# A change to a kernel

A Trainium2 kernel in raw Bass. Each change is traced through the code before it is run; then its result is given, and at the end why.

## The inputs

From the reference program:

~~~python
D_MODEL = 1024
BATCH = 1
SEQ = 1024
DEPTH = 2
CHUNK = 64
N_MIXERS = 2
EPS = 1e-6
SGU_BLOCK = 128
GMLP_HIDDEN = 2 * D_MODEL
SGU_GROUPS = 8
SGU_GROUP_DIM = GMLP_HIDDEN // SGU_GROUPS
N_HEADS = 16
HEAD_DIM = D_MODEL // N_HEADS
LEFT_CHUNKS = 8
BAND = (LEFT_CHUNKS + 1) * CHUNK
REL_MIN = -(CHUNK - 1)
REL_MAX = 128
N_REL = REL_MAX - REL_MIN + 1
D_FF = -(-(8 * D_MODEL) // (3 * 256)) * 256
N_A = (DEPTH + 1) // 2
N_B = DEPTH // 2
kernel_name = "hybrid_gmlp_chunkattn_trunk"
_drawn_inputs = setup_inputs
def setup_inputs(seed: int = 0) -> dict:
    key = jax.random.key(seed)
    ks = jax.random.split(key, 16)
    f32 = jnp.float32
    def nrm(k, shape, scale):
        return jax.random.normal(k, shape, f32) * scale
    return {
        "x": jax.random.normal(ks[0], (BATCH, SEQ, D_MODEL), f32),
        "norm_mix_g": 1.0 + nrm(ks[1], (DEPTH, D_MODEL), 0.05),
        "norm_ffn_g": 1.0 + nrm(ks[2], (DEPTH, D_MODEL), 0.05),
        "final_g": 1.0 + nrm(ks[3], (D_MODEL,), 0.05),
        "a_w_in": nrm(ks[4], (N_A, D_MODEL, 2 * GMLP_HIDDEN), D_MODEL ** -0.5),
        "a_v_gain": 1.0 + nrm(ks[5], (N_A, GMLP_HIDDEN), 0.05),
        "a_w_s": nrm(ks[6], (N_A, SGU_GROUPS, SGU_BLOCK, SGU_BLOCK), 0.5 * SGU_BLOCK ** -0.5),
        "a_b_s": 1.0 + nrm(ks[7], (N_A, SGU_GROUPS, SGU_BLOCK), 0.1),
        "a_w_out": nrm(ks[8], (N_A, GMLP_HIDDEN, D_MODEL), GMLP_HIDDEN ** -0.5),
        "b_w_qkv": nrm(ks[9], (N_B, D_MODEL, 3 * N_HEADS * HEAD_DIM), D_MODEL ** -0.5),
        "b_rel_bias": nrm(ks[10], (N_B, N_HEADS, N_REL), 0.5),
        "b_w_out": nrm(ks[11], (N_B, N_HEADS * HEAD_DIM, D_MODEL), (N_HEADS * HEAD_DIM) ** -0.5),
        "ffn_w_gate": nrm(ks[12], (DEPTH, D_MODEL, D_FF), D_MODEL ** -0.5),
        "ffn_w_up": nrm(ks[13], (DEPTH, D_MODEL, D_FF), D_MODEL ** -0.5),
        "ffn_w_down": nrm(ks[14], (DEPTH, D_FF, D_MODEL), D_FF ** -0.5),
    }
def setup_inputs(seed=0):
    import zlib
    import numpy as np
    out = dict(_drawn_inputs(seed))
    spreads = {}
    factors = {'a_v_gain': 4.039}
    for name, (base, spread) in spreads.items():
        noise = np.random.default_rng([zlib.crc32(name.encode()), seed]).standard_normal(out[name].shape)
        drawn = base * np.exp(spread * noise) if base else spread * noise
        out[name] = __import__('jax').numpy.asarray(drawn.astype(out[name].dtype))
    for name, factor in factors.items():
        out[name] = (out[name] * factor).astype(out[name].dtype)
    return out
~~~

## The kernel

This version passes the check below. Parts that the changes do not touch are left out, as marked.

~~~python
from contextlib import ExitStack
import concourse.bass as bass
from concourse import mybir
F32 = mybir.dt.float32
F32R = mybir.dt.float32r
ALU = mybir.AluOpType
ACT = mybir.ActivationFunctionType
P = 128
SEQ = 1024
D = 1024
KT = D // P
HALF = SEQ // 2
NH2 = SEQ // HALF
# ... lines 14 to 16 left out
GMLP = 2 * D
GROUPS = 8
GDIM = GMLP // GROUPS
# ... lines 20 to 24 left out
LEFT = 8 * CHUNK // P
WIN = (LEFT + 1) * P
N_REL = 192
SHIFT = P
# ... lines 29 to 45 left out
def ge(eng, sem, value):
    if isinstance(value, int) and value <= 0:
        return
    eng.wait_ge(sem, value)
# ... lines 50 to 54 left out
def trunk(nc, x_t, gains, v_gain, w_s_t, b_s, rel_rev, ident_d, w_units, out_t):
# ... lines 56 to 58 left out
    with ExitStack() as ctx:
        def sb(name, shape, dt=F32, at=ctx):
            return at.enter_context(nc.sbuf_tensor(name, shape, dt))
        def sem(name):
            return ctx.enter_context(nc.semaphore(name))
        bank = [ctx.enter_context(nc.psum_tensor(f"bank{i}", [P, 512], F32)) for i in range(4)]
        scores = ctx.enter_context(nc.psum_tensor("scores", [P, 1024], F32))
        probs_t = ctx.enter_context(nc.psum_tensor("probs_t", [P, 1024], F32))
# ... lines 67 to 74 left out
        with ExitStack() as n:
            acc = sb("acc", [P, HALF], F32, n)
            full = [sb(f"full{i}", [P, HALF], F32, n) for i in range(2)]
            rstd = [sb(f"rstd{h}", [P, HALF], F32, n) for h in range(NH2)]
        pt_hi, pt_lo = ([sb(f"pt_{name}0", [P, 2 * WIN // P, P], F32R)] for name in ("hi", "lo"))
        ones = sb("ones", [P, P])
        ident = sb("ident", [P, P])
        gain = sb("gain", [P, 5, KT])
        vgain = sb("vgain", [P, GMLP // P])
        eps = sb("eps", [P, 1])
# ... lines 85 to 100 stand in the diff
            ws_lo = sb("ws_lo", [P, P], F32R, a)
            bs = sb("bs", [P, P], F32, a)
        with ExitStack() as f:
            w_hi += [sb(f"w_hi{i}", [P, UNIT], F32R, f) for i in (4, 5)]
            w_lo += [sb(f"w_lo{i}", [P, UNIT], F32R, f) for i in (4, 5)]
            h_hi = sb("h_hi", [P, 2, SEQ], F32R, f)
            h_lo = sb("h_lo", [P, 2, SEQ], F32R, f)
        q2 = sb("q2", [P, 2, SEQ], F32R)
        k2_hi = sb("k2_hi", [P, 2, SEQ], F32R)
# ... lines 110 to 116 stand in the diff
        o_full = sb("o_full", [P, HALF])
        o_hi = sb("o_hi", [P, HALF], F32R)
        o_lo = sb("o_lo", [P, HALF], F32R)
        rel = v_raw[0][0:HEADS, :, :].rearrange("p t n -> p (t n)")[:, 0:N_REL]
        rel_pad = v_raw[1][0:HEADS, :, :].rearrange("p t n -> p (t n)")[:, 0:REV]
# ... lines 122 to 124 left out
        x_in = [[sem(f"x_in{h}_{k}") for k in range(KT)] for h in range(NH2)]
# ... lines 126 to 129 left out
        sq_done, acc_done, mean_done = sem("sq_done"), sem("acc_done"), sem("mean_done")
# ... lines 131 to 135 left out
        v_in = [sem(f"v_in{i}") for i in range(NH2)]
        ws_in, ws_masked, ws_hi_done, ws_lo_done = sem("ws_in"), sem("ws_masked"), sem("ws_hi_done"), sem("ws_lo_done")
        vs_hi, vs_lo = sem("vs_hi"), sem("vs_lo")
        mix_done = sem("mix_done")
        class Hidden:
            def __init__(self, name):
                self.mm = sem(name + "_mm")
# ... lines 143 to 148 left out
        hid = {"G": Hidden("g"), "F1": Hidden("f1"), "F2": Hidden("f2")}
        p_done, p_read = sem("p_done"), sem("p_read")
        p_hi = sem("p_hi")
        qk_done, biased, neg_done, exp_done = sem("qk_done"), sem("biased"), sem("neg_done"), sem("exp_done")
        inv_done, normed, t_done = sem("inv_done"), sem("normed"), sem("t_done")
        pt_hi_done, pt_lo_done, pv_done = sem("pt_hi_done"), sem("pt_lo_done"), sem("pv_done")
        o_hi_done, o_lo_done = sem("o_hi_done"), sem("o_lo_done")
        o_moved, o_added = sem("o_moved"), sem("o_added")
# ... lines 157 to 160 left out
        def r32(ap):
            return ap.bitcast(F32)
# ... lines 163 to 165 left out
        def x_final(eng, n, h, k):
# ... lines 167 to 169 left out
            elif before == "B":
                eng.wait_ge(p_read, p_number(PAIRS - 1, f"out{h}", k) + 1)
            else:
                its = GROUPS if before == "G" else CHUNKS
                eng.wait_ge(hid[before].added, 16 * (its - 1) + 8 * h + k + 1)
# ... lines 175 to 178 left out
        def mean_bank(n, h):
            return bank[4 + h] if NORMS[n] in ("load", "B") else bank[4 * h]
        def out_events(name, lo, hi):
            return [((name, n), n % 2) for n in range(lo, hi)]
        order = {-1: [(("q", 0), 2)]}
        for pair in range(PAIRS):
            order[pair] = [(("k", 0), 0), (("k", 1), 1), (("v", 0), 2), (("vt", 0), 1), (("v", 1), 0), (("vt", 1), 2)]
            if pair == 0:
                order[pair][:3] = [(("k", 0), 0), (("v", 0), 1), (("q first", 1), 2), (("k", 1), 1)]
# ... lines 188 to 194 stand in the diff
        number = {(pair, event): n for n, (pair, event, b) in enumerate(plan)}
        before = {(pair, event): max([m for m in range(n) if plan[m][2] == b], default=-1)
                  for n, (pair, event, b) in enumerate(plan)}
        bank_of = {(pair, event): bank[b] for pair, event, b in plan}
        P_BODY = len(order[1])
        def by_pair(table, it, event):
            if isinstance(it, int):
                return table[it, event]
            assert all(table[pair, event] == table[1, event] + (pair - 1) * P_BODY for pair in range(1, PAIRS - 1))
            return it * P_BODY + (table[1, event] - P_BODY)
        def p_number(it, what, i=0):
            return by_pair(number, it, (what, i))
        def p_bank(it, what, i=0):
# ... lines 208 to 215 stand in the diff
            return max(0, LEFT - step(s)[0]) * P
        def pt_tiles(pt, s):
            return pt[s // 2 % 2][:, s % 2 * (WIN // P) + window(s) // P:(s % 2 + 1) * (WIN // P), :]
        def flipped(ap):
            return ap.rearrange("p (t c) -> p t c", c=P)[:, :, ::-1]
        def tiled(ap):
            return ap.rearrange("p (t c) -> p t c", c=P)
        def rows_of(head):
            return slice(head * HD, (head + 1) * HD)
# ... lines 225 to 231 left out
        def _(sp):
# ... lines 233 to 242 left out
            sp.dma_start(ident[:, :], ident_d).then_inc(small_in, 16)
# ... lines 244 to 261 left out
            sp.wait_ge(y_out, 16 * NH2 * KT)
        @block.gpsimd
        def _(pool):
            def split(u, r, loads, slot):
                pool.wait_ge(raw_in[r], loads)
                pool.sem_inc(taken)
                pool.tensor_scalar(w_hi[slot][:, :], raw[r][:, :], 1.0, 1.0, ALU.mult, ALU.mult).then_inc(w_split, 1)
                pool.wait_ge(w_split, u * 2 + 1)
                pool.tensor_tensor(w_lo[slot][:, :], raw[r][:, :], r32(w_hi[slot][:, :]),
                                   ALU.subtract).then_inc(w_split, 1)
# ... lines 272 to 286 left out
            def used_g(it, s):
                if isinstance(it, int):
                    pool.wait_ge(v_done, CB * BLOCKS)
                elif s < 2:
                    pool.wait_ge(hid["G"].mm, it * 4 + (s - 1))
                else:
                    pool.wait_ge(hid["G"].down, it * 16)
            def used_f(name):
                def used(it, s):
                    if not isinstance(it, int):
                        if s < 4:
                            pool.wait_ge(hid[name].mm, it * 4 + (s // 2 - 1))
                        else:
                            pool.wait_ge(hid[name].down, it * 16)
                    elif name == "F1":
                        if s < 2:
                            pool.wait_ge(hid["G"].mm, 4 * GROUPS - 1 + s)
                        else:
                            pool.wait_ge(hid["G"].down, 16 * GROUPS)
                    else:
                        pool.wait_ge(p_done, p_number(PAIRS - 1, *[("out1p", 7), ("k", 1), ("v", 1), ("out1", 7)][min(s, 3)]) + 1)
                return used
            def used_b(it, s):
                if isinstance(it, int) and it == 0:
                    pool.wait_ge(hid["F1"].mm, 4 * CHUNKS - 1 + s // 2)
                elif isinstance(it, int):
                    last = [number[0, ("q first", 1)], number[0, ("k", 1)], number[0, ("v", 1)], number[0, ("q", 1)]][s]
                    pool.wait_ge(p_done, last + 1)
                else:
                    last = p_number(1, *[("out1p", 7), ("k", 1), ("v", 1), ("q", 1)][s])
                    pool.wait_ge(p_done, it * P_BODY + (last + 1 - 2 * P_BODY))
# ... lines 318 to 323 left out
            for h, tiles in ((0, range(KT)), (1, range(Y_DVE, KT))):
                pool.wait_ge(sq_done, 8 * (NH2 * 4 + h) + 8)
# ... lines 326 to 328 left out
                pool.wait_ge(rstd_done, 2 * (NH2 * 4 + h) + 2)
                for k in tiles:
                    scaled += 1
                    pool.wait_ge(y_gained, scaled)
                    pool.tensor_tensor(x[:, k, toks(h)], x[:, k, toks(h)], rstd[h][:, :], ALU.mult).then_inc(y_pool, 1)
        @block.tensor
        def _(pe):
            def product(out, lhs, rhs, start, stop, signal=None):
                (lh, ll), (rh, rl) = lhs, rhs
                pe.matmul(out, lh, rh, start=start, stop=False)
                pe.matmul(out, lh, rl, start=False, stop=False)
                last = pe.matmul(out, ll, rh, start=False, stop=stop)
                if signal is not None:
                    last.then_inc(signal, 1)
# ... lines 343 to 356 left out
            def mean(n, h):
                pe.wait_ge(acc_done, 7 * (NH2 * n + h) + 7)
# ... lines 359 to 417 left out
            def gmlp_event(it, h, f, s, hooks):
                def u(f):
                    pe.wait_ge(v_gelu, (CB - 1) * BLOCKS + 2 * f + 2)
                    project([bank[2 * f + 1][:, :]], f, it * 4 + (B_G + f), h, 0, None, hooks)
# ... lines 422 to 425 left out
                    u(0)
                    u(1)
                pe.wait_ge(vs_lo, it * 8 + (4 * h + 4))
# ... lines 429 to 435 stand in the diff
                    project([bank[2 * f][:, :], bank[2 * f + 1][:, :]], 2 * f, it * 6 + (u0 + 2 * f), h, norm, s.mm, hooks)
                return event
            def fill(it, what, i=0):
                ge(pe, p_read, by_pair(before, it, (what, i)) + 1)
                return p_bank(it, what, i)
            def part(it, what, h, k, unit, slot):
# ... lines 442 to 444 left out
                product(p_bank(it, what, h)[:, :], w(slot, k * P, (k + 1) * P), hn(k, toks(h)), k == 0, k == KT - 1,
                        p_done if k == KT - 1 else None)
# ... lines 447 to 451 left out
            def scores_of(it, s):
                i, head = step(s)
                if s == 0:
                    pe.wait_ge(p_read, p_number(it, "k", 1) + 1)
                    pe.wait_ge(k2_zero, 2)
                ge(pe, biased, it * 16 + s)
                off = window(s)
                tq = slice(i * P, (i + 1) * P)
                parts = ([(off, SPLIT)] if off < SPLIT else []) + [(max(off, SPLIT), WIN)]
                for at, to in parts:
                    tk = slice((i - LEFT) * P + at, (i - LEFT) * P + to)
                    out = scores[:, SHIFT + at:SHIFT + to]
                    pe.matmul(out, q2[:, head, tq], k2_hi[:, head, tk], start=True, stop=False)
                    mm = pe.matmul(out, q2[:, head, tq], k2_lo[:, head, tk], start=False, stop=True)
                mm.then_inc(qk_done, 1)
            def transpose_probs(it, s):
                i = step(s)[0]
# ... lines 469 to 475 stand in the diff
                pe.wait_ge(p_read, p_number(it, "vt", (i + 1) // 4) + 1)
                pe.wait_ge(pt_lo_done, it * 16 + (2 * c + 2))
                if c % 2 == 0:
                    ge(pe, o_added, it * 8 + c)
                both = [(key, 0, 2) for key in range(max(0, i - LEFT + 1), i + 1)]
                for key, q, n in both + ([(i - LEFT, 0, 1)] if i >= LEFT else []) + [(i + 1, 1, 1)]:
                    tiles = WIN // P
                    at = q * tiles + key - (i + q - LEFT)
                    cols = slice((2 * head + q) * P, (2 * head + q + n) * P)
                    out = bank[3][:, cols]
                    if n == 2:
                        out = tiled(out)
                    parts = [pt[c % 2][:, at:at + tiles:tiles - 1, :] if n == 2 else pt[c % 2][:, at, :]
                             for pt in (pt_hi, pt_lo)]
                    pe.matmul(out, v2[:, key, head, :], parts[0], start=head == 0 and key == both[0][0] and n == 2, stop=False)
                    mm = pe.matmul(out, v2[:, key, head, :], parts[1], start=False, stop=head == 1 and q == 1)
                    if q == 1:
                        mm.then_inc(pv_done, 1)
            def attention(it, first, last):
                u = it * 4 + B_B
                if first:
                    project([fill(-1, "q", 0)[:, :], fill(0, "k", 0)[:, :], fill(0, "v", 0)[:, :]], 0, u, 0, 2,
                            p_done, ((6, lambda: mean(2, 1)),), each=True)
                    project([fill(0, "q first", 1)[:, :], fill(0, "k", 1)[:, :]], 0, u, 1, 2, p_done, each=True)
                else:
                    for what, slot in (("k", 1), ("v", 2)):
# ... lines 502 to 512 stand in the diff
                        h = m // 2
                        pe.wait_ge(p_read, p_number(it, "v", h) + 1)
                        out = fill(it, "vt", h)
                        for t in range(4):
                            tr = pe.transpose(out[:, t * P:(t + 1) * P], atmp[h][:, t * P:(t + 1) * P], ident[:, :])
                        tr.then_inc(p_done, 1)
# ... lines 519 to 526 stand in the diff
                        if n == 0:
                            pe.wait_ge(w_split, (u + (3 if last else 4)) * 2 + 2)
                            pe.wait_ge(o_lo_done, it * 2 + 1)
                        out_product(it, "out0", n, 3 if last else 0)
                if not last:
# ... lines 532 to 551 left out
            pe.wait_ge(p_read, p_number(PAIRS - 1, "out0", 7) + 1)
            def ffn2(it, first, last):
                def hook():
                    mean(3, 1)
                def banks_free():
                    pe.wait_ge(p_read, p_number(PAIRS - 1, "out1", 7) + 1)
# ... lines 558 to 562 left out
        def _(act):
            def square(n, h, k):
                x_final(act, n, h, k)
                halves = NH2 * n + h
                if k == 0:
                    ge(act, mean_done, halves)
                    dst = sums(n, h)
                else:
                    ge(act, acc_done, 7 * halves + max(0, k - (1 if (n, h) == (3, 0) else 2)))
                    dst = square_buffer(n, h, k)
                act.activation(dst[:, :], x[:, k, toks(h)], ACT.Square).then_inc(sq_done, 1)
            def std(n, h):
                act.wait_ge(mean_done, NH2 * n + h + 1)
                act.activation(rstd[h][:, :], mean_bank(n, h)[:, :], ACT.Sqrt, bias=eps[:, 0:1]).then_inc(std_done, 1)
# ... lines 577 to 579 left out
            def hi_tiles(n, h, lo=0, hi=KT):
                for k in range(lo, hi if n < 4 else 0):
                    act.wait_ge(hn_full, 16 * n + 8 * h + k + 1)
                    act.activation(hn_hi[:, k, toks(h)], full[k % 2][:, :], ACT.Copy).then_inc(hn_hi_done, 1)
# ... lines 584 to 594 left out
            def v_block(it, first, last):
                for t in range(BLOCKS):
# ... lines 597 to 601 left out
                    act.activation(vst[r][:, :], bank[t][:, :], ACT.Gelu_apprx_tanh).then_inc(v_gelu, 1)
# ... lines 603 to 606 left out
            def load_v(g, h):
                cols = slice(g * GDIM, (g + 1) * GDIM) if isinstance(g, int) else bass.ds(g * GDIM, GDIM)
                act.dma_start(v_raw[h][:, :, :], v_scratch[4 * h:4 * h + 4, :, cols].rearrange("t p n -> p t n")
                              ).then_inc(v_in[h], 16)
# ... lines 611 to 615 left out
                    b_src = b_s[bass.ds(g, 1), :]
                act.dma_start(ws_raw[:, :], w_src).then_inc(ws_in, 16)
                act.dma_start(bs[:, :], b_src.broadcast_to([P, P])).then_inc(ws_in, 16)
            def hi_of_event(s, it, j, dst):
# ... lines 620 to 650 stand in the diff
                def one(it, first, last):
                    s = hid[name]
                    def event(j):
                        f = j % 2
                        act.wait_ge(s.mm, it * 4 + (j + 1))
                        act.activation(atmp[f][:, :], bank[2 * f][:, :], ACT.Silu).then_inc(s.act, 1)
                        hi_of_event(s, it, j, h_hi)
                    for j in range(4):
                        if last and j == 3:
                            last_half(n, lambda: event(3))
# ... lines 661 to 668 left out
            def p_hi_part(it, what, i, dst, src=None, scale=1.0):
                act.wait_ge(p_done, p_number(it, what, i) + 1)
                act.activation(dst, src if src is not None else p_bank(it, what, i)[:, :], ACT.Copy,
                               scale=scale).then_inc(p_hi, 1)
            def attention(it, first, last):
                def query_hi(it, h, name="q"):
                    act.wait_ge(p_done, p_number(it, name, h) + 1)
# ... lines 676 to 679 left out
                def key_hi(h):
                    act.wait_ge(p_done, p_number(it, "k", h) + 1)
# ... lines 682 to 686 left out
                def o_move(tiles):
                    act.wait_ge(pv_done, it * 8 + (2 * tiles + 2))
                    ge(act, o_added, it * 8 + 2 * tiles)
                    for head in range(2):
                        act.activation(o_side[rows_of(head), :], bank[3][rows_of(1 - head), head * 2 * P:(head + 1) * 2 * P],
                                       ACT.Copy).then_inc(o_moved, 1)
                if first:
                    load_bias(0)
                    query_hi(-1, 0)
                    key_hi(0)
                    hi_tiles(2, 1)
                    query_hi(0, 1, "q first")
# ... lines 699 to 732 stand in the diff
                    if m >= 12 and last:
                        square(3, 0, m - 12)
                if not last:
                    query_hi(it, 1)
                else:
                    squares(3, 0, 7)
                    std(3, 0)
                    hi_tiles(3, 0)
# ... lines 741 to 743 left out
            for h in range(NH2):
# ... lines 745 to 750 left out
            act.activation(rv[:, :], ssq[:, :], ACT.Sqrt, bias=eps[:, 0:1], scale=1.0 / GMLP).then_inc(rv_std, 1)
            for r in range(4):
                act.wait_ge(v_out[r], 2 * CB * 16)
            act.wait_ge(rel_out, 16)
            for h in range(NH2):
# ... lines 756 to 761 stand in the diff
            repeat(act, CHUNKS, ffn("F2", 4))
        @block.vector
        def _(dve):
            def add_squares(n, h, k):
                base = 7 * (NH2 * n + h)
                dve.wait_ge(sq_done, 8 * (NH2 * n + h) + k + 1)
                ge(dve, acc_done, base + k - 1)
                dve.tensor_tensor(sums(n, h)[:, :], sums(n, h)[:, :], square_buffer(n, h, k)[:, :],
                                  ALU.add).then_inc(acc_done, 1)
            def inverse(n, h, between=lambda: None):
                dve.wait_ge(std_done, NH2 * n + h + 1)
# ... lines 773 to 777 left out
                dve.wait_ge(rstd_done, 2 * (NH2 * n + h) + 2)
            def tile_full(n, h, k):
# ... lines 780 to 782 left out
                dve.scalar_tensor_tensor(full[k % 2][:, :], x[:, k, toks(h)], gain[:, n, k:k + 1], rstd[h][:, :],
                                         ALU.mult, ALU.mult).then_inc(hn_full, 1)
            def tile_lo(n, h, k):
                dve.wait_ge(hn_hi_done, 16 * n + 8 * h + k + 1)
                dve.tensor_tensor(hn_lo[:, k, toks(h)], full[k % 2][:, :], r32(hn_hi[:, k, toks(h)]),
                                  ALU.subtract).then_inc(hn_done, 1)
            def tiles(n, h):
# ... lines 790 to 830 left out
            def v_block(it, first, last):
                for t in range(BLOCKS):
# ... lines 833 to 836 left out
                    dve.tensor_tensor_reduce(mixed[:, :], vst[t % 4][:, :], vst[t % 4][:, :], 1.0, 0.0, ALU.mult,
                                             ALU.add, ssq_part[:, t:t + 1]).then_inc(v_ssq, 1)
                dve.wait_ge(v_ssq, it * 8 + 8)
                dve.tensor_tensor(ssq[:, :], ssq[:, :], ssq_part[:, :], ALU.add).then_inc(v_sum, 1)
            def split_product(s, it, j, lo, hi_part, in1, up):
                h, f = divmod(j, 2)
                ge(dve, s.lo, it * 4 + (j - 1))
                dve.tensor_tensor(full[f][:, :], up, in1, ALU.mult).then_inc(s.full, 1)
                dve.wait_ge(s.hi, it * 4 + (j + 1))
                dve.tensor_tensor(lo[:, f, toks(h)], full[f][:, :], r32(hi_part[:, f, toks(h)]),
                                  ALU.subtract).then_inc(s.lo, 1)
            def adds(s, it):
                def add(h, n):
                    d = 8 * h + n
                    dve.wait_ge(s.down, it * 16 + (d + 1))
                    dve.tensor_tensor(x[:, n, toks(h)], bank[4 + d % 4][:, :], x[:, n, toks(h)],
                                      ALU.add).then_inc(s.added, 1)
                return add
            def all_adds(s, it):
                add = adds(s, it)
# ... lines 857 to 862 stand in the diff
                dve.memset(ws_raw[CHUNK:P, 0:CHUNK], 0.0).then_inc(ws_masked, 1)
# ... lines 864 to 875 stand in the diff
                    dve.scalar_tensor_tensor(tiled(mixed[:, :]), tiled(bank[2 * f][:, :]), g_col,
                                             bs[:, None, :].broadcast_to([P, 4, P]), ALU.mult, ALU.add).then_inc(mix_done, 1)
# ... lines 878 to 890 stand in the diff
                    def event(j):
                        f = j % 2
                        dve.wait_ge(s.act, it * 4 + (j + 1))
                        split_product(s, it, j, h_lo, h_hi, atmp[f][:, :], bank[2 * f + 1][:, :])
                    for j in range(3):
                        event(j)
                        if first and j == 0:
                            dve.wait_ge(s.lo, 1)
                            tiles(n - 1, 1)
                            dve.wait_ge(hn_done, 16 * n)
                    if last:
                        last_half(s, it, n, adds(s, it), lambda: event(3))
                        if n == 4:
                            for k in range(Y_DVE):
                                dve.scalar_tensor_tensor(x[:, k, toks(1)], x[:, k, toks(1)], gain[:, 4, k:k + 1],
                                                         rstd[1][:, :], ALU.mult, ALU.mult).then_inc(y_full, 1)
# ... lines 907 to 910 left out
            def p_lo_part(it, what, i, number, dst, hi_part, src=None):
                src = src if src is not None else p_bank(it, what, i)[:, :]
                dve.wait_ge(p_hi, it * 6 + (2 + number))
                dve.tensor_tensor(dst, src, hi_part, ALU.subtract).then_inc(p_read, 1)
# ... lines 915 to 921 left out
            def mask_bias(it):
                dve.wait_ge(bias_in, (it + 1) * 16)
                dve.memset(bias[CHUNK:P, :, WIN - CHUNK:WIN], MASKED).then_inc(bias_masked, 1)
                dve.memset(bias[0:CHUNK, :, 0:CHUNK], MASKED).then_inc(bias_masked, 1)
            def attention(it, first, last):
                def out_add(name, h, n):
                    dve.wait_ge(p_done, p_number(it, name, n) + 1)
                    dve.tensor_tensor(x[:, n, toks(h)], p_bank(it, name, n)[:, :], x[:, n, toks(h)],
                                      ALU.add).then_inc(p_read, 1)
                def v_copy(h):
                    dve.wait_ge(p_done, p_number(it, "v", h) + 1)
# ... lines 933 to 940 left out
                def o_add(tiles):
                    ge(dve, o_hi_done, it * 2 + tiles // 2)
                    dve.wait_ge(o_moved, it * 8 + (2 * tiles + 2))
                    for head in range(2):
                        rows = rows_of(head)
                        dve.tensor_tensor(o_full[rows, tiles % 2 * 2 * P:(tiles % 2 + 1) * 2 * P],
                                          bank[3][rows, head * 2 * P:(head + 1) * 2 * P], o_side[rows, :],
                                          ALU.add).then_inc(o_added, 1)
                if first:
# ... lines 950 to 952 left out
                    tiles(2, 1)
                    query_lo(0, 1, "q first", 3)
                    keys_lo(1, 2)
                    for head in range(2):
                        dve.memset(r32(k2_lo[rows_of(1 - head), head, :]), 0.0).then_inc(k2_zero, 1)
                    mask_bias(0)
                else:
# ... lines 960 to 989 stand in the diff
                        h = m - 2
                        p_lo_part(it, "vt", h, 3 + h, v2_part(h, True), r32(v2_part(h, False)),
                                  by_head(p_bank(it, "vt", h)))
                    if m == 2:
                        v_copy(1)
                    if m == 14 and not last:
# ... lines 996 to 1005 stand in the diff
                        out_add("out0", 0, n)
                if not last:
                    mask_bias(it + 1)
                    query_lo(it, 1)
                    return
                for k in (6, 7):
                    add_squares(3, 0, k)
# ... lines 1013 to 1035 left out
            for h in range(NH2):
                if h == 1:
                    sum_squares(0, 1)
                inverse(0, h)
                tiles(0, h)
            repeat(dve, CB, v_block)
# ... lines 1042 to 1047 stand in the diff
            repeat(dve, CHUNKS, ffn("F2", 4))
def kernel(x, norm_mix_g, norm_ffn_g, final_g, a_w_in, a_v_gain, a_w_s, a_b_s, a_w_out, b_w_qkv, b_rel_bias,
           b_w_out, ffn_w_gate, ffn_w_up, ffn_w_down):
    import numpy as np
# ... lines 1052 to 1080 left out
    for pair in range(PAIRS):
# ... lines 1082 to 1104 left out
~~~

## The check

Each version is built for the chip and then run in the instruction-level simulator with its race detector on. The run must end, and the outputs must be finite and agree with the reference within bounds. A version can fail by a data race, a semaphore race, a deadlock, NaN or inf, wrong values, a read of memory that it has not written, or a refusal by the build. The simulator fills memory that was never written with NaN and refuses most reads of bytes that still belong to an earlier tile.

## Change 1, to the kernel above

~~~diff
--- before.py
+++ after.py
@@ -85,16 +85,16 @@
         ssq = sb("ssq", [P, BLOCKS])
         ssq_part = sb("ssq_part", [P, BLOCKS])
         rv = sb("rv", [P, BLOCKS])
-        rowmax = sb("rowmax", [P, 2])
-        negmax = sb("negmax", [P, 2])
-        rowsum = sb("rowsum", [P, 2])
-        rowinv = sb("rowinv", [P, 2])
+        rowmax = sb("rowmax", [P, 3])
+        negmax = sb("negmax", [P, 3])
+        rowsum = sb("rowsum", [P, 3])
+        rowinv = sb("rowinv", [P, 3])
         with ExitStack() as a:
             y_hi = sb("y_hi", [P, 2, SEQ], F32R, a)
             y_lo = sb("y_lo", [P, 2, SEQ], F32R, a)
             v_raw = [sb(f"v_raw{i}", [P, 4, GDIM], F32, a) for i in range(NH2)]
-            v_hi = sb("v_hi", [P, 4, GDIM], F32R, a)
-            v_lo = sb("v_lo", [P, 4, GDIM], F32R, a)
+            v_hi = [sb(f"v_hi{i}", [P, 4, GDIM], F32R, a) for i in range(NH2)]
+            v_lo = [sb(f"v_lo{i}", [P, 4, GDIM], F32R, a) for i in range(NH2)]
             mixed = sb("mixed", [P, HALF], F32, a)
             ws_raw = sb("ws_raw", [P, P], F32, a)
             ws_hi = sb("ws_hi", [P, P], F32R, a)
@@ -110,7 +110,7 @@
         k2_lo = sb("k2_lo", [P, 2, SEQ], F32R)
         v2 = sb("v2", [P, BLOCKS, 2, P], F32R)
         bias = sb("bias", [P, 2, WIN])
-        prob = [sb(f"prob{i}", [P, WIN]) for i in range(2)]
+        prob = [sb(f"prob{i}", [P, WIN]) for i in range(3)]
         pt_hi += [sb("pt_hi1", [P, 2 * WIN // P, P], F32R)]
         pt_lo += [sb("pt_lo1", [P, 2 * WIN // P, P], F32R)]
         o_side = sb("o_side", [P, 2 * P])
@@ -188,7 +188,7 @@
             if pair:
                 order[pair] += out_events("out1p", 0, KT)
             if pair < PAIRS - 1:
-                order[pair] += out_events("out0", 0, 3) + [(("q", 0), 2)] + out_events("out0", 3, KT) + [(("q", 1), 2)]
+                order[pair] += out_events("out0", 0, 2) + [(("q", 0), 2)] + out_events("out0", 2, KT) + [(("q", 1), 2)]
             else:
                 order[pair] += out_events("out0", 0, KT) + [(("out1", n), 2 + n % 2) for n in range(KT)]
         plan = [(pair, event, b) for pair in order for event, b in order[pair]]
@@ -208,8 +208,10 @@
             return bank_of[it if isinstance(it, int) else 1, (what, i)]
         V_1 = {0: (0, 1, 2), 1: (3, 4, 5, 6), 2: (7,)}
         OUT1P = {3: (0, 1), 4: (2,), 5: (3, 4), 6: (5,), 7: (6, 7)}
-        OUT0 = {11: (0,), 12: (1,), 13: (2,), 14: (3,), 15: (4,), 16: (5,), 17: (6,), 18: (7,)}
-        NEXT_Q = [{8: (0,), 9: (1, 2), 11: (3, 4), 13: (5, 6), 14: (7,)}, {16: (0,), 17: (1, 2, 3), 18: (4, 5)}]
+        OUT0 = {12: (0,), 13: (1,), 14: (2,), 15: (3,), 16: (4,), 17: (5,), 18: (6,), 19: (7,)}
+        NEXT_Q = [{8: (0,), 9: (1, 2), 11: (3, 4), 13: (5, 6), 14: (7,)}, {16: (0,), 17: (1, 2), 18: (3, 4), 19: (5,)}]
+        LAG = 3
+        STEPS = 16 + LAG + 1
         def step(s):
             return 2 * (s // 4) + s % 2, s % 4 // 2
         def window(s):
@@ -429,7 +431,7 @@
                 pe.wait_ge(ws_lo_done, it + 1)
                 ch = slice(f * P, (f + 1) * P)
                 for t in range(4):
-                    product(bank[2 * f][:, t * P:(t + 1) * P], (v_hi[:, t, ch], v_lo[:, t, ch]),
+                    product(bank[2 * f][:, t * P:(t + 1) * P], (v_hi[h][:, t, ch], v_lo[h][:, t, ch]),
                             (ws_hi[:, :], ws_lo[:, :]), True, True, s.mm if t == 3 else None)
             def ffn_event(u0, norm):
                 def event(it, h, f, s, hooks):
@@ -469,7 +471,7 @@
                 pe.wait_ge(normed, it * 16 + (s + 1))
                 ge(pe, pt_lo_done, it * 16 + s)
                 for j in range(max(0, LEFT - i), LEFT + 1):
-                    t = pe.transpose(probs_t[:, j * P:(j + 1) * P], prob[s % 2][:, j * P:(j + 1) * P], ident[:, :])
+                    t = pe.transpose(probs_t[:, j * P:(j + 1) * P], prob[s % 3][:, j * P:(j + 1) * P], ident[:, :])
                 t.then_inc(t_done, 1)
             def values(it, c):
                 i, head = step(2 * c)
@@ -502,11 +504,11 @@
                         for h in range(NH2 if what == "k" else 1):
                             for k in range(KT):
                                 part(it, what, h, k, u + slot, slot)
-                for m in range(19):
-                    if 0 <= m - 2 < 16:
-                        transpose_probs(it, m - 2)
+                for m in range(STEPS):
                     if m < 16:
                         scores_of(it, m)
+                    if 0 <= m - LAG < 16:
+                        transpose_probs(it, m - LAG)
                     for k in V_1.get(m, ()):
                         part(it, "v", 1, k, u + 2, 2)
                     if m in (1, 3):
@@ -519,8 +521,8 @@
                     for h in range(NH2 if not last else 0):
                         for k in NEXT_Q[h].get(m, ()):
                             part(it, "q", h, k, u + 3, 3)
-                    if m >= 4 and m % 2 == 0:
-                        values(it, m // 2 - 2)
+                    if m >= 5 and m % 2 == 1:
+                        values(it, (m - 5) // 2)
                     for n in OUT1P.get(m, ()) if not first else ():
                         out_product(it, "out1p", n, 0)
                     for n in OUT0.get(m, ()):
@@ -620,31 +622,34 @@
                 act.wait_ge(s.full, it * 4 + (j + 1))
                 h, f = divmod(j, 2)
                 act.activation(dst[:, f, toks(h)], full[f][:, :], ACT.Copy).then_inc(s.hi, 1)
+            def v_his(it, h):
+                act.wait_ge(v_in[h], (it + 1) * 16)
+                ge(act, hid["G"].mm, it * 4 + (2 * h - 2))
+                for t in range(4):
+                    act.activation(v_hi[h][:, t, :], v_raw[h][:, t, :], ACT.Copy,
+                                   scale=rv[:, 4 * h + t:4 * h + t + 1]).then_inc(vs_hi, 1)
             def gmlp(it, first, last):
                 s = hid["G"]
+                if not last:
+                    for h in range(NH2):
+                        act.wait_ge(vs_lo, it * 8 + (4 * h + 4))
+                        load_v(it + 1, h)
                 act.wait_ge(ws_masked, it + 1)
                 ge(act, s.mm, it * 4)
                 act.activation(ws_hi[:, :], ws_raw[:, :], ACT.Copy).then_inc(ws_hi_done, 1)
                 def event(j):
-                    h, f = divmod(j, 2)
-                    if f == 0:
-                        act.wait_ge(v_in[h], (it + 1) * 16)
-                        ge(act, s.mm, it * 4 + 2 * h)
-                        for t in range(4):
-                            act.activation(v_hi[:, t, :], v_raw[h][:, t, :], ACT.Copy,
-                                           scale=rv[:, 4 * h + t:4 * h + t + 1]).then_inc(vs_hi, 1)
+                    f = j % 2
                     act.wait_ge(s.mm, it * 4 + (j + 1))
                     act.activation(atmp[f][:, :], bank[2 * f + 1][:, :], ACT.Gelu_apprx_tanh).then_inc(s.act, 1)
                     hi_of_event(s, it, j, y_hi)
+                    if f == 1 and not last:
+                        v_his(it + 1, j // 2)
                 for j in range(3):
                     event(j)
                 if last:
                     last_half(1, lambda: event(3))
                     return
                 event(3)
-                act.wait_ge(vs_lo, (it + 1) * 8)
-                for h in range(NH2):
-                    load_v(it + 1, h)
                 act.wait_ge(ws_lo_done, it + 1)
                 load_ws(it + 1)
             def ffn(name, n):
@@ -699,34 +704,35 @@
                 else:
                     key_hi(0)
                 key_hi(1)
-                for m in range(19):
-                    if 0 <= m - 2 < 16:
-                        s = m - 2
+                for m in range(STEPS):
+                    if 0 <= m - 1 < 16:
+                        s = m - 1
+                        c = slice(s % 3, s % 3 + 1)
+                        act.wait_ge(inv_done, it * 16 + (s + 1))
+                        act.activation(prob[s % 3][:, window(s):], prob[s % 3][:, window(s):], ACT.Copy,
+                                       scale=rowinv[:, c]).then_inc(normed, 1)
+                    if m < 16:
+                        off = window(m)
+                        c = slice(m % 3, m % 3 + 1)
+                        act.wait_ge(neg_done, it * 16 + (m + 1))
+                        act.activation(prob[m % 3][:, off:], prob[m % 3][:, off:], ACT.Exp, bias=negmax[:, c],
+                                       accum_out=rowsum[:, c]).then_inc(exp_done, 1)
+                    if 0 <= m - LAG < 16:
+                        s = m - LAG
                         act.wait_ge(t_done, it * 16 + (s + 1))
                         ge(act, pv_done, it * 8 + (s // 2 - 1))
                         act.activation(pt_tiles(pt_hi, s), tiled(probs_t[:, window(s):WIN]), ACT.Copy
                                        ).then_inc(pt_hi_done, 1)
-                    if 0 <= m - 1 < 16:
-                        s = m - 1
-                        act.wait_ge(inv_done, it * 16 + (s + 1))
-                        act.activation(prob[s % 2][:, window(s):], prob[s % 2][:, window(s):], ACT.Copy,
-                                       scale=rowinv[:, s % 2:s % 2 + 1]).then_inc(normed, 1)
-                    if m < 16:
-                        off = window(m)
-                        act.wait_ge(neg_done, it * 16 + (m + 1))
-                        act.activation(prob[m % 2][:, off:], prob[m % 2][:, off:], ACT.Exp,
-                                       bias=negmax[:, m % 2:m % 2 + 1],
-                                       accum_out=rowsum[:, m % 2:m % 2 + 1]).then_inc(exp_done, 1)
                     if m in (1, 3):
                         p_hi_part(it, "vt", m // 2, v2_part(m // 2, False), by_head(p_bank(it, "vt", m // 2)))
                     if m == 15 and not last:
                         load_bias(it + 1)
-                    if m in (6, 10, 14, 18):
-                        o_move((m - 6) // 4)
-                    if m in (10, 18):
-                        act.wait_ge(o_added, it * 8 + (4 if m == 10 else 8))
-                        if m == 18 or not first:
-                            act.wait_ge(p_done, p_number(it, "out0" if m == 18 else "out1p", 7) + 1)
+                    if m in (7, 11, 15, 19):
+                        o_move((m - 7) // 4)
+                    if m in (11, 19):
+                        act.wait_ge(o_added, it * 8 + (4 if m == 11 else 8))
+                        if m == 19 or not first:
+                            act.wait_ge(p_done, p_number(it, "out0" if m == 19 else "out1p", 7) + 1)
                         act.activation(flipped(o_hi[:, :]), tiled(o_full[:, :]), ACT.Copy).then_inc(o_hi_done, 1)
                     if m == 14 and not last:
                         query_hi(it, 0)
@@ -756,6 +762,8 @@
                 load_v(0, h)
             load_ws(0)
             act.wait_ge(rv_done, 1)
+            for h in range(NH2):
+                v_his(0, h)
             repeat(act, GROUPS, gmlp)
             repeat(act, CHUNKS, ffn("F1", 2))
             repeat(act, PAIRS, attention)
@@ -857,6 +865,11 @@
                 for h in range(NH2):
                     for k in range(KT):
                         add(h, k)
+            def v_los(it, h, tiles):
+                for t in tiles:
+                    dve.wait_ge(vs_hi, it * 8 + (4 * h + t + 1))
+                    dve.scalar_tensor_tensor(v_lo[h][:, t, :], v_raw[h][:, t, :], rv[:, 4 * h + t:4 * h + t + 1],
+                                             r32(v_hi[h][:, t, :]), ALU.mult, ALU.subtract).then_inc(vs_lo, 1)
             def gmlp(it, first, last):
                 s = hid["G"]
                 dve.wait_ge(ws_in, (it + 1) * 32)
@@ -864,12 +877,7 @@
                 dve.wait_ge(ws_hi_done, it + 1)
                 dve.tensor_tensor(ws_lo[:, :], ws_raw[:, :], r32(ws_hi[:, :]), ALU.subtract).then_inc(ws_lo_done, 1)
                 def event(j):
-                    h, f = divmod(j, 2)
-                    if f == 0:
-                        for t in range(4):
-                            dve.wait_ge(vs_hi, it * 8 + (4 * h + t + 1))
-                            dve.scalar_tensor_tensor(v_lo[:, t, :], v_raw[h][:, t, :], rv[:, 4 * h + t:4 * h + t + 1],
-                                                     r32(v_hi[:, t, :]), ALU.mult, ALU.subtract).then_inc(vs_lo, 1)
+                    f = j % 2
                     dve.wait_ge(s.mm, it * 4 + (j + 1))
                     ge(dve, s.full, it * 4 + j)
                     g_col = vgain[:, 2 * it + f:2 * it + f + 1] if isinstance(it, int) else vgain[:, bass.ds(it * 2 + f, 1)]
@@ -878,13 +886,21 @@
                     dve.wait_ge(mix_done, it * 4 + (j + 1))
                     dve.wait_ge(s.act, it * 4 + (j + 1))
                     split_product(s, it, j, y_lo, y_hi, atmp[f][:, :], mixed[:, :])
-                for j in range(3):
-                    event(j)
+                event(0)
+                event(1)
+                if not last:
+                    v_los(it + 1, 0, range(4))
+                event(2)
                 if last:
                     last_half(s, it, 1, adds(s, it), lambda: event(3))
-                else:
-                    event(3)
-                    all_adds(s, it)
+                    return
+                event(3)
+                add = adds(s, it)
+                for h in range(NH2):
+                    for k in range(KT):
+                        add(h, k)
+                        if k % 4 == 3:
+                            v_los(it + 1, 1, [2 * h + k // 4])
             def ffn(name, n):
                 def one(it, first, last):
                     s = hid[name]
@@ -960,30 +976,30 @@
                     for h in range(NH2):
                         keys_lo(h, 1 + h)
                     v_copy(0)
-                for m in range(19):
+                for m in range(STEPS):
                     if 0 <= m - 1 < 16:
                         s = m - 1
-                        c = slice(s % 2, s % 2 + 1)
+                        c = slice(s % 3, s % 3 + 1)
                         dve.wait_ge(exp_done, it * 16 + (s + 1))
                         dve.reciprocal(rowinv[:, c], rowsum[:, c]).then_inc(inv_done, 1)
-                    if 0 <= m - 2 < 16:
-                        s = m - 2
-                        dve.wait_ge(pt_hi_done, it * 16 + (s + 1))
-                        dve.tensor_tensor(pt_tiles(pt_lo, s), tiled(probs_t[:, window(s):WIN]),
-                                          r32(pt_tiles(pt_hi, s)), ALU.subtract).then_inc(pt_lo_done, 1)
                     if m < 16:
                         off = window(m)
-                        c = slice(m % 2, m % 2 + 1)
+                        c = slice(m % 3, m % 3 + 1)
                         dve.wait_ge(qk_done, it * 16 + (m + 1))
                         if m == 0:
                             dve.wait_ge(bias_masked, it * 2 + 2)
-                        ge(dve, t_done, it * 16 + (m - 1))
+                        ge(dve, t_done, it * 16 + (m - 2))
                         dve.sem_inc(step_begun)
-                        dve.tensor_tensor_reduce(prob[m % 2][:, off:], scores[:, SHIFT + off:SHIFT + WIN],
+                        dve.tensor_tensor_reduce(prob[m % 3][:, off:], scores[:, SHIFT + off:SHIFT + WIN],
                                                  bias[:, step(m)[1], off:], 1.0, -3.0e38, ALU.add, ALU.max,
                                                  rowmax[:, c]).then_inc(biased, 1)
                         dve.wait_ge(biased, it * 16 + (m + 1))
                         dve.tensor_scalar(negmax[:, c], rowmax[:, c], -1.0, None, ALU.mult).then_inc(neg_done, 1)
+                    if 0 <= m - LAG < 16:
+                        s = m - LAG
+                        dve.wait_ge(pt_hi_done, it * 16 + (s + 1))
+                        dve.tensor_tensor(pt_tiles(pt_lo, s), tiled(probs_t[:, window(s):WIN]),
+                                          r32(pt_tiles(pt_hi, s)), ALU.subtract).then_inc(pt_lo_done, 1)
                     if m >= 14 and last:
                         add_squares(3, 0, m - 13)
                     if m in (2, 3):
@@ -996,10 +1012,10 @@
                         query_lo(it, 0)
                     for n in OUT1P.get(m, ()) if not first else ():
                         out_add("out1p", 1, n)
-                    if m in (6, 10, 14, 18):
-                        o_add((m - 6) // 4)
-                    if m in (10, 18):
-                        dve.wait_ge(o_hi_done, it * 2 + (1 if m == 10 else 2))
+                    if m in (7, 11, 15, 19):
+                        o_add((m - 7) // 4)
+                    if m in (11, 19):
+                        dve.wait_ge(o_hi_done, it * 2 + (1 if m == 11 else 2))
                         dve.tensor_tensor(flipped(o_lo[:, :]), tiled(o_full[:, :]), flipped(r32(o_hi[:, :])),
                                           ALU.subtract).then_inc(o_lo_done, 1)
                     for n in OUT0.get(m, ()):
@@ -1042,6 +1058,8 @@
             dve.wait_ge(rv_std, 1)
             dve.reciprocal(rv[:, :], rv[:, :]).then_inc(rv_done, 1)
             dve.wait_ge(rv_done, 1)
+            for h in range(NH2):
+                v_los(0, h, range(4))
             repeat(dve, GROUPS, gmlp)
             repeat(dve, CHUNKS, ffn("F1", 2))
             repeat(dve, PAIRS, attention)
~~~

### Trace

1. The diff, in order.
- `rowmax`, `negmax`, `rowsum`, `rowinv` go from 2 to 3 columns.
- `v_hi`, `v_lo` become two tiles each, one per half.
- `prob` goes from 2 to 3 tiles.
- The plan puts `("q", 0)` after two `out0` events instead of three. `OUT0` moves to trips 12 to 19, `NEXT_Q[1]` gains trip 19, `LAG = 3`, `STEPS = 20`.
- PE: the mixing products read `v_hi[h]`, `v_lo[h]`. Transposes read `prob[s % 3]`, run 3 trips late and come after the scores. `values` run at odd m from 5.
- ACT: `v_his` runs an iteration ahead and `load_v` moves to the start of `gmlp`. The attention loop has 20 trips, reordered, with `o_move` and `o_hi` one trip later.
- DVE: `v_los` runs ahead, part of it inside the adds. The attention loop has 20 trips with the same delays.
- Prologues call `v_his(0, h)` and `v_los(0, h, ...)`.

2. Space. `a` gains 8 KiB. The exit stacks appear to let `a`, `f` and the later tiles share addresses, the last group being larger. That group gains 2560 bytes from `prob2`. Lines 67 to 74 are left out, so no total can be formed.

3. Does `v_his(it + 1, h)` overwrite `v_hi[h]` while PE reads it? It waits `hid["G"].mm >= (it + 1) * 4 + 2h - 2`. For it=0, h=0 that is 2, the last mixing product of half 0. For h=1 it is 4. For it=3, h=1 it is 16, again the last product. `v_los(it + 1, h)` waits on `vs_hi`, so it inherits this order for `v_lo[h]`. Closed.

4. Does `load_v(it + 1, h)` overwrite a live `v_raw[h]`? ACT first waits `vs_lo >= it * 8 + 4h + 4`. Each `vs_lo` increment follows a DVE read that itself waited for `vs_hi`. For it=0 these values are 4 and 8, supplied by the prologue. For it=3 they are 28 and 32, supplied by trip 2. One DMA per `v_in[h]` is in flight. Closed.

5. Is there a cycle in `gmlp`? DVE after event(1) needs `vs_hi` from ACT's `v_his(it + 1, 0)`, which needs ACT event(1), whose `s.full` DVE has already signalled. The four tiles of half 1 at (h,k) = (0,3), (0,7), (1,3), (1,7) need `v_his(it + 1, 1)`, after ACT event(3). DVE has finished event(3) by then. ACT at the next start needs those `vs_lo`, which DVE gives before its next `ws_masked`. No cycle appears. On the last trip `not last` skips both.

6. `prob` with three slots. DVE at trip m writes `prob[m % 3]` after `t_done >= it * 16 + m - 2`. For m=3 that is 1, so the transposes of step 0 are done. For m=15 it is 13, step 12. Across pairs, m=0 writes slot 0, last used by step 15, while the wait covers only step 13. DVE's earlier `pt_lo` for step 15 waited `pt_hi_done` 16, which followed `t_done` 16. Closed by that chain.

7. Pipeline order. Step s is transposed at m = s + 3. `pt_lo` of step 2c + 1 comes at m = 2c + 4 and `values(c)` at m = 2c + 5. c=0 is at 5 and c=7 at 19. `o_move(0)` at m=7 needs `pv_done` 2, from c=0 and c=1. For c=2 at m=9 PE needs `o_added` 2, given at m=7. The `pt` slot wait `s // 2 - 1` still covers c = s//2 - 2. Closed.

8. The plan. At m=14 PE finishes q half 0 before `out0` 2, and DVE runs `query_lo` before `out_add` 2, which matches two `out0` events ahead of `("q", 0)`. q half 1 gets k=0 to 5 in the loop, as before. The numbering agrees.

9. Which unchanged lines inside the 20-trip loops depend on the old 19? ACT has `if m >= 12 and last: square(3, 0, m - 12)`, then `squares(3, 0, 7)` after the loop. Over 19 trips, m=12..18 gave k=0..6 and the tail gave k=7. Over 20 trips, m=19 now also gives `square(3, 0, 7)`. The body of `squares` is left out, but the old split fits only a start at 7, so k=7 is squared twice.

10. DVE has `if m >= 14 and last: add_squares(3, 0, m - 13)`, then `for k in (6, 7): add_squares(3, 0, k)`. Over 19 trips, m=14..18 gave k=1..5. Over 20 trips, m=19 gives k=6, and the printed tail adds k=6 again and then 7. All these lines are printed.

11. Numbers for (n,h) = (3,0): halves = 6, base = 42. Adds k=1..5 bring `acc_done` to 47. The add at m=19 makes 48, the repeated k=6 makes 49 and k=7 makes 50. The repeated k=6 waits only `sq_done >= 55` and `acc_done >= 47`, both already met.

12. Is the repeated read of the square buffer ordered against ACT? ACT's `square` for k=7 waits `acc_done >= 7 * 6 + (7 - 1) = 48`, met by the first k=6 add. The special `1 if (n, h) == (3, 0) else 2` requires all earlier adds to be done, as a single buffer would; `square_buffer` itself is left out. If it is one buffer, ACT writes it at m=19 once `out_add("out0", 0, 7)` has signalled `p_read`, while DVE goes straight on to its repeated add. No wait separates them.

13. A second place needs no buffer assumption. PE's `mean(3, 0)` waits `acc_done >= 7 * 6 + 7 = 49`. That count now arrives with the repeated k=6 add, before k=7. The k=7 add then writes `sums(3, 0)` while PE may read it for the mean. The k=7 add's own wait is `acc_done >= 48`, which the first k=6 add already met, so it does not even wait for the repeated add that updates the same tile. The Trainium skill's VectorE page says the DRAIN does not make a same-engine read after write safe.

14. ACT's second `square` of k=7 also finds 48 already met. DVE's k=7 add starts at `sq_done >= 56`, which the first k=7 square meets. The second write to that buffer can overlap this read, whichever buffer k=7 uses.

15. Could the run stop earlier? At m=19 of the last pair DVE's add k=6 needs square 6 from ACT trip 18, which needs `out_add` 6 of DVE trip 18. ACT's `o_hi` precedes its square 7, and DVE's `o_lo` precedes `out_add` 7. No cycle is found.

16. Weighing. The gMLP prefetch and the three-slot `prob` close. The last pair's square sum does not: the loop bound grew by one and the tails stayed at `(6, 7)` and 7. The sum would also count tile 6 twice, a wrong value, but the unordered accesses to the square buffer and to `sums(3, 0)` come first, and the race detector is on. The forecast is a data race in the last attention pair.

Verdict before the run: it fails with a data race (chance of passing: 4 in 100).

### Result

The version failed with a data race.

~~~text
RaceCondition: Single-core race (core 0)
WRITE(atmp1) without proper synchronization with prior op READ(atmp1) which is DVE instruction #1754, but this WRITE is only synchronized with DVE instructions through #1753.
Prior Instruction I-9575 : DVE TensorTensor wait:S[acc_done]>=47 out=[dt.float32@atmp0_set:[[512, 128], [1, 512]]] in=[dt.float32@atmp0_set:[[512, 128], [1, 512]], dt.float32@atmp1_set:[[512, 128], [1, 512]]] op=AluOpType.add  update:S[acc_done]++1
Current Instruction I-7556 : ACT Activation wait:S[acc_done]>=48 out=[dt.float32@atmp1_set:[[512, 128], [1, 512]]] in=[dt.float32@x_set+7168:[[8192, 128], [1, 512]], 0, 1, 0] func=ActivationFunctionType.Square  update:S[sq_done]++1
~~~

## Trying a fix

Step 12 found it, with step 10's repeated `add_squares(3, 0, 6)`: I-9575 is that add, waiting `acc_done` 47 and reading `atmp1`; I-7556 is the `square` of k=7, released at 48 by the first k=6 add. Both trip guards must stop before m=19.

~~~diff
--- before.py
+++ after.py
@@ -737,5 +737,5 @@
                     if m == 14 and not last:
                         query_hi(it, 0)
-                    if m >= 12 and last:
+                    if 12 <= m < 19 and last:
                         square(3, 0, m - 12)
                 if not last:
@@ -1001,5 +1001,5 @@
                         dve.tensor_tensor(pt_tiles(pt_lo, s), tiled(probs_t[:, window(s):WIN]),
                                           r32(pt_tiles(pt_hi, s)), ALU.subtract).then_inc(pt_lo_done, 1)
-                    if m >= 14 and last:
+                    if 14 <= m < 19 and last:
                         add_squares(3, 0, m - 13)
                     if m in (2, 3):
~~~

ACT again squares k=0 to 6 in the loop and 7 in the tail; DVE adds 1 to 5, then 6 and 7. `acc_done` reaches 48 with the only k=6 add and 49 with k=7, so `square` and `mean(3, 0)` wait rightly. The twentieth trip keeps `o_move`, `o_hi`, `o_lo` and `out0` 7. No space or plan count moves, and no wait cycle appears. The remaining risk is a fault in left-out lines reached only later. Chance of passing: 86 in 100.

The patched version passed the check.

The pass confirms that bounding both guards cures the fault: each square and add runs once and no order is added. That the tail makes square 7 alone is inferred, since the body of `squares` is left out. It keeps every part of the change. "Both trip guards must stop before m=19" is too strong: DVE's tail could become `(7,)` instead. Neither hunk was run alone, and the patched version was not run on a chip.

## Why change 1 failed

By the code's counts, a wait for `acc_done` of 42 + 6 stands for "add 6 has read the buffer" only while each add is issued once. The range of 19 trips ensured that, since the guards had no upper bound of their own. A chip can be harmed: by the code, DVE makes one add too many. It sums tile 6 twice, or tile 7 twice where ACT's square 7 has already replaced the buffer.

The trace in hindsight. Steps 9 to 12 decided it. The recount agrees, as do `sq_done` 55 and 56. One clause of step 16 says too much: the sum counts tile 6 twice only if the repeated add reads the buffer before square 7 replaces it.

Step 12 rested on the left-out `square_buffer`; the message settles that it is `atmp1`, with `atmp0` as the sum. Step 2 guessed at the memory layout; the failing version did build. Step 9 inferred the left-out body of `squares`.

The second faults, `mean(3, 0)` released too early at 49 and square 7 issued twice, are not in the patched version, where 49 again follows add 7. The pass supports the closures of steps 3 to 8 in the simulator only.

To carry over. When a software-pipelined loop gains a trip, recheck each guard of the form `m >= a` that has no upper bound against the tail that finishes its range, and recount the semaphore values that a repeated item shifts.
